# Row-wise absolute-max kernel with a hand-synchronised critical section: how the program ends after its output stores

A Trainium2 kernel in Tile, reviewed for correctness before it was run.

## The reference

~~~python
import numpy as np
def setup_inputs():
    return {
        "x": np.random.randn(8192, 8192).astype(np.float32),
    }
def reference(x: np.ndarray) -> np.ndarray:
    return np.linalg.norm(x, ord=np.inf, axis=1)
import numpy as _np_drawn
_drawn = setup_inputs
def setup_inputs():
    _np_drawn.random.seed(28297910)
    return _drawn()
~~~

## The kernel before

This version deadlocked:

~~~text
DeadlockException: Deadlock detected!
  line 181, in kernel: with _tile.TileContext(nc) as tc:
~~~

~~~python
from contextlib import ExitStack
import concourse.bass as bass
import concourse.tile as tile
from concourse import mybir
from concourse._compat import with_exitstack
P = 128
FP32 = mybir.dt.float32
MAX = mybir.AluOpType.max
HEAD = 4
PAIRS = 28
PIECES = (
    [[8192]] * HEAD
    + [[16384]] * 23
    + [[8192, 8192], [7232, 9152], [6720, 9664], [8640, 7744], [5568, 5568, 5248]]
    + [[4480, 3712], [3392, 1920, 2880], [2752, 1600, 2048, 1792]]
    + [[1792, 1664, 1472, 1280, 1088, 896]]
)
RING = 3 * 16384
CUT = 48
K = 4
LANES = 24
@with_exitstack
def kernel_body(
    ctx: ExitStack,
    tc: tile.TileContext,
    x: bass.AP,
    out: bass.AP,
):
    nc = tc.nc
    n_rows, n_cols = x.shape
    R = n_rows // P
    assert R == 64 and n_cols == 8192
    X_ONE = 2 * PAIRS
    n_ones = R - 1 - X_ONE
    single = ctx.enter_context(tc.tile_pool(name="single", bufs=1))
    psum_pool = ctx.enter_context(tc.tile_pool(name="psum", bufs=1, space=bass.MemoryType.PSUM))
    ring = single.tile([P, RING], FP32)
    res = single.tile([P, R - 1], FP32)
    part = single.tile([P, R - 1 - CUT, K], FP32)
    ident = single.tile([P, P], FP32)
    n_last = len(PIECES[-1]) - 1
    w_last = PIECES[-1][-1]
    last = single.tile([P, w_last + n_last], FP32)
    fin = single.tile([P, 1], FP32)
    fin_sb = single.tile([1, P], FP32)
    sb_ones = single.tile([n_ones, P], FP32)
    sb_pairs = single.tile([PAIRS, P, 2], FP32)
    ps_ones = psum_pool.tile([n_ones, P], FP32)
    ps_pairs = [psum_pool.tile([PAIRS, P], FP32, name=f"ps_pairs{r}") for r in range(2)]
    fin_ps = psum_pool.tile([1, P], FP32)
    landed = [tc.alloc_semaphore(f"landed{i}") for i in range(LANES)]
    reduced = tc.alloc_semaphore("reduced")
    ready = tc.alloc_semaphore("ready")
    turned = tc.alloc_semaphore("turned")
    copied = tc.alloc_semaphore("copied")
    stored = tc.alloc_semaphore("stored")
    loads = []
    at = 0
    next_pair, next_one = 0, X_ONE
    for widths in PIECES:
        k = sum(widths) // n_cols
        if k == 2:
            row, next_pair = next_pair, next_pair + 2
        else:
            row, next_one = next_one, next_one + 1
        off = 0
        for w in widths:
            if at + w > RING:
                at = 0
            loads.append((row, off, w, k, at))
            at += w
            off += w
    n_loads = len(loads)
    joined_before = n_loads - len(PIECES[-1])
    with tc.tile_critical():
        nc.gpsimd.memset(part, 0.0).then_inc(ready)
        nc.gpsimd.memset(ident, 0.0).then_inc(ready)
        nc.gpsimd.affine_select(
            out=ident, in_=ident, compare_op=mybir.AluOpType.not_equal, fill=1.0, base=0,
            pattern=[[-1, P]], channel_multiplier=1,
        )._wait_ge(ready, 2).then_inc(ready)
        count = 0
        done_at = []
        def dve(ins):
            nonlocal count
            count += 1
            return ins.then_inc(reduced)
        def absmax(dst, src):
            return dve(nc.vector.tensor_reduce(
                out=dst, in_=src, axis=mybir.AxisListType.X, op=MAX, apply_absolute_value=True,
            ))
        n_part = {}
        nc.vector.wait_ge(ready, 1)
        for i, (row, off, w, k, at) in enumerate(loads):
            final = i == n_loads - 1
            buf = last[:, :w] if final else ring[:, at : at + w]
            src = x[row * P : (row + k) * P].rearrange("(p r) m -> p (r m)", r=k)
            load = nc.sync.dma_start(out=buf, in_=src[:, off : off + w])
            load.then_inc(landed[i % LANES], 16)
            if not final:
                over = [
                    j for j in range(i)
                    if loads[j][4] < at + w and at < loads[j][4] + loads[j][2]
                ]
                if over:
                    load._wait_ge(reduced, done_at[over[-1]])
            def first(ins):
                ins._wait_ge(landed[i % LANES], 16 * (i // LANES + 1))
            if i == joined_before:
                nc.vector.wait_ge(reduced, count)
                dve(nc.vector.tensor_reduce(
                    out=res[:, CUT:], in_=part, axis=mybir.AxisListType.X, op=MAX,
                ))
                joined = count
            if final:
                nc.vector.wait_ge(reduced, count)
                first(absmax(fin[:, :1], last))
                break
            s = 0
            while s < w:
                r = row + (off + s) // n_cols
                left = n_cols - (off + s) % n_cols
                c = (w - s) // n_cols if left == n_cols else 0
                if c and r + c <= CUT:
                    e = s + c * n_cols
                    red = absmax(
                        res[:, r : r + c],
                        buf[:, s:e].rearrange("p (c m) -> p c m", m=n_cols),
                    )
                else:
                    e = min(w, s + left)
                    h = n_part.get(r, 0)
                    n_part[r] = h + 1
                    if r == R - 1:
                        red = absmax(last[:, w_last + h : w_last + h + 1], buf[:, s:e])
                    else:
                        red = absmax(part[:, r - CUT, h : h + 1], buf[:, s:e])
                if s == 0:
                    first(red)
                s = e
            done_at.append(count)
        nc.tensor.wait_ge(ready, 3)
        nc.tensor.wait_ge(reduced, joined)
        both = res[:, :X_ONE].rearrange("p (g r) -> p g r", r=2)
        for r in range(2):
            nc.tensor.transpose(ps_pairs[r], both[:, :, r], ident).then_inc(turned)
            nc.scalar.copy(sb_pairs[:, :, r], ps_pairs[r])._wait_ge(turned, r + 1).then_inc(copied)
        nc.tensor.transpose(ps_ones, res[:, X_ONE:], ident).then_inc(turned)
        nc.scalar.copy(sb_ones, ps_ones)._wait_ge(turned, 3).then_inc(copied)
        nc.scalar.dma_start(
            out=out[: X_ONE * P].rearrange("(g p r) -> g p r", p=P, r=2), in_=sb_pairs
        )._wait_ge(copied, 2).then_inc(stored, 16)
        nc.scalar.dma_start(
            out=out[X_ONE * P : (R - 1) * P].rearrange("(r p) -> r p", p=P), in_=sb_ones
        )._wait_ge(copied, 3).then_inc(stored, 16)
        nc.tensor.transpose(fin_ps, fin, ident)._wait_ge(reduced, count).then_inc(turned)
        nc.vector.tensor_copy(out=fin_sb, in_=fin_ps)._wait_ge(turned, 4).then_inc(copied)
        nc.sync.dma_start(
            out=out[(R - 1) * P :].rearrange("(r p) -> r p", p=P), in_=fin_sb
        )._wait_ge(copied, 4).then_inc(stored, 16)
    tc.keep_in_program_order(nc.gpsimd.wait_ge(stored, 48))
_INS = ['x']
_OUTS = [((8192,), 'float32')]
def kernel(**inputs):
    import numpy as _np
    import concourse.bacc as _bacc
    import concourse.tile as _tile
    from concourse import mybir as _mybir
    from concourse.bass_utils import run_bass_kernel_spmd as _run
    nc = _bacc.Bacc("TRN2", target_bir_lowering=False, num_devices=1)
    arrays, args = {}, []
    for name in _INS:
        a = _np.ascontiguousarray(inputs[name])
        if a.dtype.kind in "iu":
            a = a.astype(_np.int64)
        arrays[f"in_{name}_dram"] = a
        args.append(nc.dram_tensor(f"in_{name}_dram", a.shape, _mybir.dt.from_np(a.dtype), kind="ExternalInput").ap())
    for i, (shape, dtype) in enumerate(_OUTS):
        dt = _mybir.dt.from_np(_np.dtype(dtype))
        args.append(nc.dram_tensor(f"out_{i}_dram", shape, dt, kind="ExternalOutput").ap())
    with _tile.TileContext(nc) as tc:
        kernel_body(tc, *args)
    r = _run(nc, [arrays], core_ids=[0])
    got = tuple(r.results[0][f"out_{i}_dram"] for i in range(len(_OUTS)))
    return got[0]
~~~

## The change

The kernel computes the largest absolute value of each row of an 8192 by 8192 fp32 matrix. It streams rows through a three-slot SBUF ring, reduces them on VectorE, transposes the per-row results on TensorE and stores them contiguously. Semaphores inside one critical section order the engines. This version drops the separate GpSimd instruction after the section, on which the previous build stopped with a deadlock, and leaves the end of the program to the `TileContext` exit.

~~~diff
--- before.py
+++ after.py
@@ -157,9 +157,9 @@
         nc.vector.tensor_copy(out=fin_sb, in_=fin_ps)._wait_ge(turned, 4).then_inc(copied)
         nc.sync.dma_start(
             out=out[(R - 1) * P :].rearrange("(r p) -> r p", p=P), in_=fin_sb
         )._wait_ge(copied, 4).then_inc(stored, 16)
-    tc.keep_in_program_order(nc.gpsimd.wait_ge(stored, 48))
+    pass
 _INS = ['x']
 _OUTS = [((8192,), 'float32')]
 def kernel(**inputs):
     import numpy as _np
~~~

## The check

The check is the build for the chip, then a run in the instruction-level simulator with its race detector on. The run must end, and the outputs must be finite and agree with the reference within bounds. The ways it can end:

A. it passes
B. a data race: two accesses to the same memory (SBUF, PSUM or DRAM) that nothing orders, a PSUM bank conflict among them
C. a semaphore race: a wait that different increments can meet, or an increment or clear that is not ordered with a wait and can change what the wait sees
D. deadlock or hang: instructions wait on each other for ever, whether the build finds the cycle, the simulator stops, or the run times out
E. NaN or inf turns up in an output or on the way
F. wrong values: finite, but they differ from the reference by more than the check allows
G. a read of memory that was never written or still holds another tile's data, or an access out of bounds
H. the build refuses the kernel: no space, an operand or instruction that the hardware rules do not allow, or a check of the builder such as low-precision accumulation
I. the chip stops the program with an error

## The review, before the run

**The earlier deadlock.** Each queue inside the section was followed for a cycle.
- GpSimd raises `ready` to 3 and waits on nothing external.
- Each load waits only for `done_at` of an earlier load, and VectorE takes loads in order.
- TensorE waits for `ready` 3, `joined` and the final `count`, all of which are reached.
- `turned` reaches 2+1+1 = 4 and `copied` reaches 3+1 = 4, matching the last waits.
- No cycle is found, and every pool tile has its own name, so no slot is contested.

The removed `wait_ge(stored, 48)` had a correct count (three stores of 16). It was the only instruction outside the section, so it is the likely cause of the build's deadlock, and removing it should clear that.

**Ring reuse.** The 53 loads were laid out by hand.
- Loads 4 to 26 cycle through 32768, 0 and 16384.
- Loads 27 to 37 end exactly at 49152.
- Loads 38 to 51 run from 0 to 31872.
- Each overwrite waits for the last overlapping reader. Load 51 at 30784 waits for load 34, for example.
- `reduced` is raised by VectorE alone and in order, so the count is sound.

**Lanes.** `landed[i % LANES]` is shared by loads 24 apart. Load 52 reuses the lane of load 28 and carries no wait. It is queued behind load 51, which waited for load 34, so load 28 was already consumed. Its threshold, 16·3 = 48, matches loads 4, 28 and 52. Safe.

**Partials.**
- Rows 48 to 62 use at most four columns of `part` (row 62 uses four, K = 4).
- `part` is zeroed before VectorE's `wait_ge(ready, 1)`, and zero is neutral for absolute values.
- Row 63 fills five extra columns of `last` plus the 896 loaded ones, so the final reduction reads nothing unwritten.
- The join and the final reduction are both preceded by `nc.vector.wait_ge(reduced, count)`.

**Layout and space.** Pair g, partition p, element r is row 256g+2p+r on both the load and the store side. The single rows match as well. SBUF use is about 199 KiB per partition, under the roughly 208 KiB that the Trainium skill's SBUF page gives as usable. The PSUM tiles sit in separate banks. The numerics are exact maxima and fp32 transposes.

**`copied`.** Two engines raise it: ScalarE three times, and VectorE once through `nc.vector.tensor_copy(out=fin_sb, in_=fin_ps)`. The stores wait with `_wait_ge(copied, 2)` and `_wait_ge(copied, 3)`. VectorE's copy waits only for `turned` 4, and TensorE never waits for ScalarE. On paper, value 2 could therefore be one ScalarE copy plus VectorE's copy. Timing makes this remote, because the last load is normally still streaming, but no line forbids it.

**`stored`, least trusted.** The three stores still do `.then_inc(stored, 16)`, and after the change nothing waits on `stored`. The last instructions of SP and ScalarE only issue DMAs. The Trainium skill's DMA page puts completion near 2 µs after issue, with the increments arriving as data lands.

Every other semaphore has its final increments consumed by a wait or raised by an engine instruction. For `stored`, no visible line orders its 48 increments before the end of the context, where allocated semaphores are cleared and given back. Drains and barriers on the engines do not prove that these hand-signalled DMAs of SP and ScalarE have landed. The deleted wait was the only such proof.

The values themselves would probably be right once the DMAs land, so the more likely complaint is about the semaphore. It passes only if the exit drain also covers DMAs issued inside the critical section, or if no clear of `stored` is checked.

Chances: A 29%, B 5%, C 48%, D 12%, E 1%, F 1%, G 2%, H 2%, I 0%.

Forecast: C

## The result

The version failed with a semaphore race.

~~~text
SemaphoreRace: DVE (I-206) increments semaphore 127:copied from 3 to 4 and is not ordered after Activation (I-203)'s wait for it >= 2, which can be met by Activation (I-198) (incremented it to 1), Activation (I-200) (incremented it to 2) and also by Activation (I-198) (incremented it to 1) and this update: on hardware the wait may pass after either.
~~~

## The repair

A later version passed the same check. Against the failing version:

~~~diff
--- before.py
+++ after.py
@@ -53,6 +53,7 @@
     ready = tc.alloc_semaphore("ready")
     turned = tc.alloc_semaphore("turned")
     copied = tc.alloc_semaphore("copied")
+    whole = tc.alloc_semaphore("whole")
     stored = tc.alloc_semaphore("stored")
     loads = []
     at = 0
@@ -154,11 +155,11 @@
             out=out[X_ONE * P : (R - 1) * P].rearrange("(r p) -> r p", p=P), in_=sb_ones
         )._wait_ge(copied, 3).then_inc(stored, 16)
         nc.tensor.transpose(fin_ps, fin, ident)._wait_ge(reduced, count).then_inc(turned)
-        nc.vector.tensor_copy(out=fin_sb, in_=fin_ps)._wait_ge(turned, 4).then_inc(copied)
+        nc.vector.tensor_copy(out=fin_sb, in_=fin_ps)._wait_ge(turned, 4).then_inc(whole)
         nc.sync.dma_start(
             out=out[(R - 1) * P :].rearrange("(r p) -> r p", p=P), in_=fin_sb
-        )._wait_ge(copied, 4).then_inc(stored, 16)
-    pass
+        )._wait_ge(whole, 1).then_inc(stored, 16)
+        nc.gpsimd.wait_ge(stored, 48)
 _INS = ['x']
 _OUTS = [((8192,), 'float32')]
 def kernel(**inputs):
~~~

## Which parts matter

Each of these was run through the same check:

- only the part of the repair at lines 56 to 56 (from `stored = tc.alloc_semaphore("stored")`) of the failing version: failed with a semaphore race, as before

## Why

**The fault.** Two engines raise `copied`, and some waits on it are meant to count only one of them.

- ScalarE raises it three times, with `nc.scalar.copy(sb_pairs[:, :, r], ps_pairs[r])._wait_ge(turned, r + 1).then_inc(copied)` for r = 0 and 1, then with the copy into `sb_ones`.
- VectorE raises it once, with `nc.vector.tensor_copy(out=fin_sb, in_=fin_ps)._wait_ge(turned, 4).then_inc(copied)`.
- The store of `sb_pairs`, issued from ScalarE, carries `_wait_ge(copied, 2)`. It needs the two `sb_pairs` copies, but the wait only counts to two.

**How the message comes about.** The store of `sb_pairs` is the only instruction that waits for `copied` >= 2, so it is I-203. I-198 and I-200 bring `copied` to 1 and 2, so they are the copies of trips r = 0 and r = 1. I-206 is VectorE's only increment of `copied`.

VectorE's copy waits only for `turned` 4. All four increments of `turned` come from TensorE. TensorE waits for `ready` and `reduced`, never for `copied`, so all four transposes can finish while a ScalarE copy is still outstanding.

One order the waits allow is this:
1. The copy for r = 0 raises `copied` to 1.
2. The remaining transposes finish, and `turned` reaches 4.
3. VectorE's copy raises `copied` to 2.
4. The store's wait passes while `sb_pairs[:, :, 1]` is still unwritten.

The message says VectorE raised the value "from 3 to 4". The simulated timing was therefore the intended one, and the complaint is that nothing enforces it. By the same arithmetic, `_wait_ge(copied, 3)` could be met by two ScalarE copies and VectorE's, before `sb_ones` is complete. The message does not mention that wait. `_wait_ge(copied, 4)` needs all four increments and is not ambiguous.

**Relation to the change.** The change touches none of these lines, so the ambiguity was already in the version that deadlocked. Deleting the `wait_ge(stored, 48)` after the section went with the end of that deadlock, and this fault was then reported.

**The repair.**
- `.then_inc(whole)` takes VectorE's increment off `copied`. ScalarE becomes the only engine that raises it, in its own order, so value 2 can only mean the first two copies and value 3 all three.
- `_wait_ge(whole, 1)` gives the last store a semaphore with one increment and one wait.
- `whole = tc.alloc_semaphore("whole")` supplies the name. Run alone it failed as before, since nothing used the semaphore yet.

This is a cure. The early-store order above is no longer possible.

`nc.gpsimd.wait_ge(stored, 48)`, now inside the critical section, has nothing to do with the message about `copied`. It waits for the three stores to land (3 × 16 = 48).

**Not settled.** The `whole` lines without the GpSimd wait were not run. It is therefore open whether the check would next have objected to `stored` having no waiter. The smallest part of the repair that the message supports is the three `whole` lines alone, not run.

## On a chip

The code allows real harm: the ScalarE store could send `sb_pairs` (or `sb_ones`) to DRAM before its last copy is written, giving wrong output rows. The Trainium skill's PSUM page says a sequencer waits only for earlier instructions to be dispatched, so sharing the ScalarE queue is no substitute for the wait. It would take a late ScalarE copy, because VectorE's increment comes only after the last pieces are loaded and reduced; no chip run is shown.

## The review in hindsight

The letter was right and the true cause was in the text, but it was not the cause the forecast leaned on. Under **`copied`** the review wrote that "value 2 could therefore be one ScalarE copy plus VectorE's copy" and that "no line forbids it", which is exactly what the tool reported.

In the same sentence as the second quotation it played this down with "Timing makes this remote". That let likely timing outweigh a missing ordering. The check asks which increments can meet a wait, and it objected although VectorE's increment in fact took the value from 3 to 4.

The place named as deserving the least trust was `stored`, argued from an assumption about how semaphores are handed back at the context's exit. No printed line supports that step, and no run shows it to be a fault.

The code was enough to rank the two the other way. `copied` has increments from two engines and a wait of 2 below their total of 4, with no wait on `copied` in TensorE's chain that would put ScalarE first. The changed line drew the suspicion, while the fault lay in lines the change left alone.

## What to carry to other kernels

For every semaphore raised by more than one engine, list the increments and ask which subsets can meet each wait below the total. If a wait is meant for one engine's work, give the other engine its own semaphore, and do not count likely timing as an order. When a change clears a build-time deadlock, review the untouched synchronisation as well, because the deadlock may have kept earlier faults from being reported.
